# A change to a kernel

A Trainium2 kernel in raw Bass. Each change is traced through the code before it is run; then its result is given, and at the end why.

## The inputs

From the reference program:

~~~python
D_MODEL = 1024
BATCH = 1
SEQ = 256
DEPTH = 1
CTX_LEN = 256
GRID_W = 64
POOL_WINDOWS = (2, 4, 8, 16)
POOL_GROUPS = len(POOL_WINDOWS)
POOL_GROUP_DIM = 128
POOL_WIDTH = POOL_GROUPS * POOL_GROUP_DIM
GLA_HEADS = 4
GLA_DK = D_MODEL // 2
GLA_DV = D_MODEL
GLA_HK = GLA_DK // GLA_HEADS
GLA_HV = GLA_DV // GLA_HEADS
GLA_GATE_RANK = 16
GLA_GATE_NORMALIZER = 16.0
GLA_CHUNK = 64
N_BRANCHES = 2
IN_WIDTHS = (POOL_WIDTH, GLA_DK, GLA_DK, GLA_DV, GLA_DV, N_BRANCHES * D_MODEL, 2 * GLA_GATE_RANK)
IN_SPLITS = tuple(int(s) for s in np.cumsum(IN_WIDTHS)[:-1])
D_IN = int(sum(IN_WIDTHS))
N_GROUPS = 4
EXPERTS_PER_GROUP = 8
N_EXPERTS = N_GROUPS * EXPERTS_PER_GROUP
TOP_K_IN_GROUP = 2
D_EXPERT = D_MODEL // 2
MOD_CHUNKS = 6
EPS = 1e-6
DEPTH_2 = 2
CHUNK = 64
RMS_EPS = 1e-6
DN_WIDTH = D_MODEL // 2
DN_DHEAD = 128
DN_HEADS = DN_WIDTH // DN_DHEAD
DN_CONV = 4
SA_WIDTH = D_MODEL // 4
SA_DHEAD = 64
SA_HEADS = SA_WIDTH // SA_DHEAD
SA_DKV = SA_DHEAD
IDX_HEADS = 4
def setup_inputs(seed=0):
    out = dict(first_inputs(seed))
    for name, value in second_inputs(seed + 1).items():
        if name != "x":
            out[name + "_2"] = value
    return out
def setup_inputs(seed=0):
    import zlib
    import numpy as np
    out = dict(_drawn_inputs(seed))
    spreads = {}
    factors = {'router_grp_b': 8.0,
     'router_exp_b': 4.342,
     'hg_lb_2': 8.0,
     'hg_norm_2': 10.397,
     'gla_onorm_g': 2.914,
     'dn_norm_2': 5.892,
     'g_ffn_post_2': 3.044}
    for name, (base, spread) in spreads.items():
        noise = np.random.default_rng([zlib.crc32(name.encode()), seed]).standard_normal(out[name].shape)
        drawn = base * np.exp(spread * noise) if base else spread * noise
        out[name] = jnp.asarray(drawn.astype(out[name].dtype))
    for name, factor in factors.items():
        out[name] = (out[name] * factor).astype(out[name].dtype)
    return out
~~~

## The kernel

This version passes the check below. Parts that the changes do not touch are left out, as marked.

~~~python
from contextlib import ExitStack
import numpy as np
import concourse.bass as bass
from concourse import mybir
ALU = mybir.AluOpType
ACT = mybir.ActivationFunctionType
F32 = mybir.dt.float32
I32 = mybir.dt.int32
AX = mybir.AxisListType
P = 128
D = 1024
T = 256
KT = D // P
TT = T // P
# ... lines 15 to 31 left out
SLOTS = 64
FEW = 32
FIXED, LARGE = 8, 8
VISITS, GATHERS = 16, 12
PAIRS = N_EXP // 2
# ... lines 37 to 107 left out
    offs, arrs, at = {}, [], 0
# ... lines 109 to 126 left out
    at = 0
# ... lines 128 to 132 left out
def build(nc, W, out):
    offs, _ = constants()
    ctx = ExitStack()
    with ctx:
# ... lines 137 to 157 left out
        xT = sb("xT", [P, KT, T])
# ... lines 159 to 172 left out
        PS = ctx.enter_context(nc.psum_tensor("PS", [P, 8, 512], F32))
# ... lines 174 to 184 left out
        ml = [sem(f"expert_in{i}") for i in range(6)]
        w1_read, w3_read, y_full = sem("w1_read"), sem("w3_read"), sem("y_full")
# ... lines 187 to 192 left out
        def S(name):
            return sem(name)
# ... lines 195 to 197 left out
            def bank(self, pe, key):
                b = self.banks[len(self.at) % len(self.banks)]
                if bank_uses[b]:
                    pe.wait_ge(psum_free[b], bank_uses[b])
                bank_uses[b] += 1
                units_done[0] += 1
                self.at[(self.layer, key)] = (units_done[0], b, bank_uses[b])
                return b
# ... lines 206 to 221 left out
        ph1, ph2, ph3 = Phase(range(1, 8)), Phase(range(4, 8)), Phase([4, 5, 6, 7, 0, 1, 2, 3])
        def th(t):
            return slice(t * P, (t + 1) * P)
# ... lines 225 to 362 left out
        ytok = A2.take(D)
        PT = A2.take(T)
        hid_few = hid.rearrange("p f s -> p (f s)")[:, 0:4 * SLOTS].rearrange("p (f s) -> p f s", f=4)
# ... lines 366 to 404 left out
        sc3 = A3.take(KT, T)
# ... lines 406 to 506 left out
        g2b = A3.view[:, 15360:15360 + KT * P].rearrange("p (k c) -> p k c", k=KT)
# ... lines 508 to 518 left out
        at = 0
# ... lines 520 to 559 left out
        MOD_SLABS = ((0, 1), (2, 3), (4, 5), (6, 7))
        for n, after in enumerate((("u", 0), ("gate", 0), ("gate", 1), ("gate", 3))):
            ks = MOD_SLABS[n]
# ... lines 563 to 591 left out
        LATE_BASE = loaded1[1] + 32 * (T // FEW)
# ... lines 593 to 621 left out
        def _(pe):
# ... lines 623 to 651 left out
            def modulation(h, ns):
                for n in ns:
                    src, arrived, count = first_place(h, n)
                    pe.wait_ge(arrived, count)
                    for k in range(2):
                        for j in range(4):
                            last = mm(PS[32 * j:32 * (j + 1), 0, T * h:T * (h + 1)], csil[:, 2 * n + k, :],
                                      src[:, k, j // 2, (j % 2) * T:(j % 2 + 1) * T],
                                      start=(n == 0 and k == 0), stop=(n == FIRST_PIECES - 1 and k == 1),
                                      skip_group_check=True)
# ... lines 662 to 859 left out
            for h in range(GH):
                for n, group in enumerate(KV_UNITS):
# ... lines 862 to 876 left out
                for t in range(TT):
                    place = slice(t * 256, (t + 1) * 256)
                    mm(PS[:, b, place], scT[:, h, t, :], vtok[:, 2 + t, h * 256:(h + 1) * 256], start=(t == 0),
                       stop=False, skip_group_check=True)
                    for d in range(2):
                        for c in (2 * t, 2 * t + 1):
# ... lines 883 to 885 left out
                            last = mm(PS[r, b, place], qd[:, d, h, c * CH:(c + 1) * CH], st, start=False,
                                      stop=(c == NCH - 1 and d == 1), skip_group_check=True)
# ... lines 888 to 914 left out
            def out_steps(step):
                for j in range(2):
# ... lines 917 to 921 left out
                    elif step == "two":
# ... lines 923 to 944 left out
                    for i in range(2):
                        for k in range(4):
                            last = mm(PS[:, ph1.place((bank, "wo", j)), th(i)], w4[:, k, th(i)], b4[:, k, :],
                                      start=(step in ("one", "two", "five") and i == 0 and k == 0),
                                      stop=(step in ("two", "four", "three") and i == 1 and k == 3), skip_group_check=True)
# ... lines 950 to 984 left out
            def clear(banks):
                for z in banks:
                    mm(PS[:, z, :], ytok[:, 0:P], ytok[:, 0:512], start=True, stop=True)
# ... lines 988 to 992 left out
            mm(PS[:, b, 0:32], C("before"), m32[0][:, 0], start=True, stop=False, skip_group_check=True)
            for o in (32, 64):
                mm(PS[:, b, o:o + 32], C("ones"), m32[0][:, 0], start=False, stop=False, skip_group_check=True)
            clear(range(2, 3))
            pe.wait_ge(S("routing"), 2)
            mm(PS[:, b, 64:96], C("ones"), m32[0][:, 1], start=False, stop=False, skip_group_check=True)
            mm(PS[:, b, 32:64], C("before"), m32[0][:, 1], start=False, stop=True, skip_group_check=True).then_inc(psum_full, 1)
            clear(range(3, 4))
            rounds = pe.alloc_register("rounds")
# ... lines 1002 to 1009 left out
            def scatter(f):
                return mm(PS[:, f // 2, (f % 2) * T:(f % 2 + 1) * T], ytok[:, f * P:(f + 1) * P], PT,
                          start=False, stop=False, skip_group_check=True)
            def expert_slab(s, k):
                return ring[:, s, :].rearrange("p (k n) -> p k n", k=k)
            def weight_rows(e, j, k, spare):
# ... lines 1016 to 1019 left out
                return expert_slab(2 * j + e, KT)[:, k, :]
# ... lines 1021 to 1026 left out
            def visit(i, m, spare, first=False):
# ... lines 1028 to 1030 left out
                for j in range(2):
                    for e in range(2):
                        if j and e and spare:
                            pe.wait_ge(lent_in, i * 8 * len(fourth_parts) + LENT_BASE)
                        elif j and e:
                            pe.wait_ge(ml[3], i * 8 + 8)
                        elif j and spare:
                            pe.wait_ge(wm[2], i * 8 + SPARE_W3_BASE)
                        elif j:
                            pe.wait_ge(ml[2], i * 8 + 8)
                        elif spare:
                            pe.wait_ge(wm[e], i * 8 + SPARE_BASE[e])
                        else:
                            pe.wait_ge(ml[e], i * 8 + 8)
# ... lines 1045 to 1054 left out
                    last.then_inc(w3_read if j else w1_read, 1)
                if not first:
                    pe.wait_ge(S("y_lo"), i - 1)
                    pe.wait_ge(S("y_hi"), i - 1)
# ... lines 1059 to 1064 left out
                if not first:
                    for f in range(KT):
                        last = scatter(f)
# ... lines 1068 to 1071 left out
                for e in range(2):
                    pe.wait_ge(ml[4 + e], i * 16)
                if spare:
                    pe.wait_ge(early_half, loaded1[2] + 64)
                for n, f in [(n, f) for f in range(4) for n in range(2)] if first else [(n, f) for n in range(2) for f in range(4)]:
                    for e in range(2):
                        last = mm(PS[e * SLOTS:(e + 1) * SLOTS, 6 + n, :], hid[:, f, e * SLOTS:(e + 1) * SLOTS],
                                  expert_slab(4 + e, 4)[:, f, n * 512:(n + 1) * 512], start=(f == 0), stop=(f == 3))
                    if first and f == 1 and n:
                        last.then_inc(half_read, 1)
                    if f == 3:
                        last.then_inc(y_full if n else S("y_half"), 1)
            def small_visit(i, m, h, more=True, late=None):
                few = lambda g, e: slice(g * SLOTS + e * FEW, g * SLOTS + (e + 1) * FEW)
# ... lines 1086 to 1088 left out
                for j in range(2):
                    for e in range(2):
                        if j and e and h:
                            pe.wait_ge(lent_in, i * 8 * len(fourth_parts) + LENT_BASE)
                        elif j and e:
                            pe.wait_ge(ml[3], i * 8 + 8)
                        elif j and h:
                            pe.wait_ge(wm[2], i * 8 + SPARE_W3_BASE)
                        elif j:
                            pe.wait_ge(ml[2], i * 8 + 8)
                        elif h:
                            pe.wait_ge(wm[e], i * 8 + SPARE_BASE[e])
                        else:
                            pe.wait_ge(ml[e], i * 8 + 8)
                        if j and h == 0 and e == 0:
                            pe.wait_ge(S("pt_ready"), m - 1)
                        for k in range(KT):
                            for g in range(2):
                                last = mm(PS[few(g, e), 4 + j, 0:256], hg[:, k, few(h, e)],
                                          weight_rows(e, j, k, h)[:, g * 256:(g + 1) * 256],
                                          start=(k == 0), stop=(k == KT - 1))
                    last.then_inc(w3_read if j else w1_read, 1)
                pe.wait_ge(S("y_lo"), i - 1)
                pe.wait_ge(S("y_hi"), i - 1)
                if h == 0:
                    for f in range(KT // 2):
                        scatter(f)
                elif more:
# ... lines 1117 to 1124 left out
                if h == 0:
                    for f in range(KT // 2, KT):
                        last = scatter(f)
                    last.then_inc(S("scattered"), 1)
                else:
                    weights_turn(m)
                pe.wait_ge(S("hid_ready"), i)
# ... lines 1132 to 1149 stand in the diff
                    ph2.freed(pe, ("h2t", 1, g))
                gather(m0)
                for key in (("route", 1), "rank"):
                    ph2.freed(pe, key)
                pe.wait_ge(S("rounds_ready"), 1)
                pe.reg_load(rounds, rounds_i[0:1, 0:1])
                visit(i0, m0, False, first=True)
                with pe.Fori(0, 3) as p:
                    visit(pe.snap(r * VISITS + p * 2 + 2), pe.snap(r * GATHERS + p * 2 + 2), True)
                    visit(pe.snap(r * VISITS + p * 2 + 3), pe.snap(r * GATHERS + p * 2 + 3), False)
                visit(pe.snap(r * VISITS + 8), pe.snap(r * GATHERS + 8), True)
                with pe.Fori(0, 3) as q:
                    m = pe.snap(r * GATHERS + q + 9)
                    small_visit(pe.snap(r * VISITS + q * 2 + 9), m, 0)
                    small_visit(pe.snap(r * VISITS + q * 2 + 10), m, 1)
                m9 = pe.snap(r * GATHERS + GATHERS)
                small_visit(pe.snap(r * VISITS + 15), m9, 0)
                i9 = pe.snap(r * VISITS + 16)
                pe.wait_ge(S("rounds_ready"), 2)
                late = pe.value_load(late_halves[0:1, 0:1], min_val=LATE_BASE + 64 - 32 * (T // FEW), max_val=LATE_BASE + 32)
                small_visit(i9, m9, 1, more=False, late=pe.snap(late + r * 32))
                pe.wait_ge(S("y_lo"), i9)
                pe.wait_ge(S("pt_ready"), m9)
                for f in range(KT):
# ... lines 1174 to 1192 stand in the diff
                pe.wait_ge(ll[i % 3], total3[i % 3] * ph3.layer + loads3[i])
                return ring[:, i % 3, 0:k * n].rearrange("p (k n) -> p k n", k=k)
            def by_feature(w, key, c0, ntile, rhs, K=KT):
                for g in range(0, ntile, 2):
                    tiles(ph3, (key, g // 2), [(half(i), lambda k, f=g + i: w[:, k, c0 + f * P:c0 + (f + 1) * P], rhs)
# ... lines 1198 to 1203 left out
            def turn(key, parts):
                b = ph3.bank(pe, key)
                for i, v in enumerate(parts):
                    last = nc.tensor.transpose(PS[:, b, i * P:(i + 1) * P], v, C("ident"))
                last.then_inc(psum_full, 1)
            for l in range(LAYERS):
# ... lines 1210 to 1229 left out
                def key_part(b, t):
                    for k in range(KT):
                        last = mm(PS[:, b, th(t)], w[:, k, BK0 - BQ0:TOK0], ready[t](k), start=(k == 0), stop=(k == KT - 1))
                    if t:
                        last.then_inc(psum_full, 1)
# ... lines 1235 to 1240 stand in the diff
                query_part(b_bq, w, 0, range(1))
                if l:
                    tail_sums[0]()
                query_part(b_bq, w, 0, range(1, 2))
                w_qi = slab3("bi", n=T)
# ... lines 1246 to 1263 left out
                for t in range(TT):
                    pairs_by_rows("is", qi, kii, t)
# ... lines 1266 to 1271 left out
                def mix_step(unit, step):
# ... lines 1273 to 1279 left out
                    elif step == "two":
                        w4, b4 = raw(0, 1), rows(1, 0)
                    elif step == "five":
# ... lines 1283 to 1285 left out
                    elif step == "six":
# ... lines 1287 to 1290 left out
                    elif step == "seven":
                        pe.wait_ge(S("held_copied"), mix_held(unit, "six"))
                        w4, b4 = mix_sums[unit][0], mix_rows[2]
                    elif step == "three":
# ... lines 1295 to 1300 left out
                    for i in range(2):
                        for k in range(4):
                            last = mm(PS[:, ph3.place((bank, unit)), th(i)], w4[:, k, th(i)], b4[:, k, :],
                                      start=(step in ("one", "two", "five") and i == 0 and k == 0),
                                      stop=(step in ("two", "three", "four") and i == 1 and k == 3), skip_group_check=True)
# ... lines 1306 to 1319 left out
                for i, m in enumerate(("incl", "blk")):
# ... lines 1321 to 1336 left out
                for g in range(4):
                    pe.wait_ge(S("qkv_steps"), due("qkv_steps", g // 2 + 1))
                    tiles(ph3, ("l2", g), [(half(i), lambda k: C("ones"), lambda k, f=2 * g + i: sc3[:, f, :])
# ... lines 1340 to 1435 left out
                for n in range(NCH):
# ... lines 1437 to 1463 left out
                    elif n == 1:
# ... lines 1465 to 1469 left out
                for par, ns in ((0, (0, 2)), (1, (1,))):
                    tiles(ph3, ("hS", par), [
# ... lines 1472 to 1474 left out
                        for j, n in enumerate(ns) for i in range(2)], 1)
# ... lines 1476 to 1478 left out
                for i in range(DNH):
                    for n in range(NCH):
                        o, r_ = (TT * i + n // 2) * CH, chunk(n % 2)
                        mm(PS[:, b_oa[n % 2], o:o + CH], u[r_, n // 2, i, :], QK[r_, i, n // 2, :],
                           start=(i == 0 and n < 2), stop=False, skip_group_check=True)
                for i in range(DNH):
                    for n in range(1, NCH):
                        o = (TT * i + n // 2) * CH
                        last = mm(PS[:, b_oa[n % 2], o:o + CH], Sd[n - 1][:, i, :], eG[:, i, n * CH:(n + 1) * CH],
                                  start=False, stop=(i == DNH - 1 and n >= NCH - 2), skip_group_check=True)
# ... lines 1489 to 1494 left out
                def attended(j, tiles_):
                    w = slab3("out", j)
                    for i in tiles_:
                        for k in (4, 5):
                            mm(PS[:, b_out[j], th(i)], w[:, k, th(i)], cat[:, k, th(0)], start=(i == 0 and k == 4), stop=False,
                               skip_group_check=True)
# ... lines 1501 to 1503 left out
                for g in range(2):
                    for i in range(2):
                        last = mm(PS[:, b_oam[g], half(i)], C("ones"), sc3[:, 2 * g + i, :], start=True, stop=True)
# ... lines 1507 to 1509 left out
                for i in range(2):
                    for n in range(1, NCH):
                        o = (i * TT + n // 2) * CH
                        mm(PS[:, b_oc[n % 2], o:o + CH], Sh[:, n - 1, i, :], eB[:, i, n * CH:(n + 1) * CH],
                           start=(i == 0 and n <= 2), stop=False, skip_group_check=True)
# ... lines 1515 to 1618 left out
                for j in range(FIRST_SUMMED, FFT // 2):
# ... lines 1620 to 1627 left out
                    if j == 3 and l + 1 == LAYERS:
                        pe.wait_ge(S("x_new"), due("x_new", 4))
                        for g in range(2):
                            turn(("xt", g), [xT[:, 4 * g + k, th(1)] for k in range(4)])
# ... lines 1632 to 1640 left out
                def down_product(name, s):
# ... lines 1642 to 1647 left out
                    elif name == "four":
                        w4, b4 = down_quarter(s, 1, 1), down_tokens(s, 4)
                    elif name == "three":
# ... lines 1651 to 1655 left out
                    for i in range(4):
                        for k in range(2):
                            last = mm(PS[:, b, th(i)], w4[:, k, th(i)], b4[:, k, :], start=(s == 0 and i == 0 and k == 0),
                                      stop=(s == DOWN_SUMMED - 1 and i == 3 and k == 1), skip_group_check=True)
                    last.then_inc(S("sum_products"), 1)
                for name, s in order[[n for n, _ in enumerate(order) if order[n] == ("one", "d0")][0]:]:
# ... lines 1662 to 1675 left out
                def out_turned(t, g, b):
                    pe.wait_ge(S("x_new"), due("x_new", 5 + 2 * t + g))
                    for k in range(4):
                        last = nc.tensor.transpose(PS[:, b, th(k)], xT[:, 4 * g + k, th(t)], C("ident"))
# ... lines 1680 to 1698 left out
            def scaled_turned(ks):
                pe.wait_ge(S("f_scaled"), ks[-1] // 2 + 1)
                for k in ks:
                    last = nc.tensor.transpose(PS[:, b_ft[k // 4], th(k % 4)], fT[:, k, th(1)], C("ident"))
                return last
            def token_sums(ks):
                pe.wait_ge(S("sq_f"), due("sq_f", 9 + ks[-1] // 2))
                for k in ks:
# ... lines 1707 to 1714 left out
        def _(sp):
            early = offs["one"][0] + 1
            sp.dma_start(cst[:, 0:early], W["consts"][:, 0:early]).then_inc(consts_in, 16)
            for s, name in enumerate(("ctx", "x")):
# ... lines 1719 to 1726 left out
            def key_half(h):
                ks = slice(KT // 2 * h, KT // 2 * (h + 1))
                sp.dma_start(slot(0)[:, ks], SL1[0][2][:, ks]).then_inc(wl[0] if h else first_keys_in, 16)
# ... lines 1730 to 1732 left out
            for n in range(FIRST_PIECES):
                if n == 2:
                    ph1.read(sp, ("xT", 3))
# ... lines 1736 to 1738 left out
            for i, (name, j, src) in enumerate(SL1[1:], 1):
                if i < 3:
                    sp.wait_ge(S("mod_read"), 2 * i)
                else:
# ... lines 1743 to 1754 left out
                    elif SL1[i - 3][0:2] in SEVEN:
                        sp.wait_ge(S("sum_products"), seven_products(SL1[i - 3][0:2], 7))
                        sp.wait_ge(S("weights_summed"), seven_sums(SL1[i - 3][0:2], 4))
                    elif SL1[i - 3][0] == "mod":
# ... lines 1759 to 1772 left out
            def fetch(s, src, k):
                sp.dma_start(ring[:, s, :].rearrange("p (k n) -> p k n", k=k), src).then_inc(ml[s], 16)
# ... lines 1775 to 1811 left out
            rounds = sp.value_load(rounds_i[0:1, 0:1], min_val=1, max_val=T // FEW)
            visits = sp.snap(rounds * PAIRS)
# ... lines 1814 to 1818 left out
            def refill(v, spare, now, following):
                sp.wait_ge(w1_read, v)
# ... lines 1821 to 1825 left out
                sp.wait_ge(w3_read, v)
                second_matrices_to_come(spare, following)
                sp.wait_ge(y_full, v)
# ... lines 1829 to 1837 left out
            def first_refill(now, following):
# ... lines 1839 to 1841 left out
                sp.wait_ge(w1_read, 1)
                for e in range(2):
                    fetch_half(e, source("moe_w1", following[e]), 1, ml[e])
                sp.wait_ge(w3_read, 1)
# ... lines 1846 to 1849 left out
                sp.wait_ge(y_full, 1)
                for e in range(2):
                    fetch_half(4 + e, source("moe_w2", now[e]), 1, ml[4 + e])
            def late_refill(v, n, now, following):
# ... lines 1854 to 1858 left out
                sp.wait_ge(w3_read, v)
# ... lines 1860 to 1862 left out
                sp.wait_ge(y_full, v)
                if n == 2:
                    for part in range(2):
                        for e in range(2):
                            fetch_half(4 + e, source("moe_w2", now[e]), part, late_half if part else ml[4 + e])
# ... lines 1868 to 1874 left out
            sp.sem_inc(late_half, 32 * (T // FEW))
# ... lines 1876 to 1878 left out
            with sp.Fori(1, sp.snap(rounds * (PAIRS // 2) - 2)) as q:
                for n in range(2):
                    v = sp.snap(q * 2 + 1 + n)
                    refill(v, n == 1, expert_pair(v), expert_pair(sp.snap(q * 2 + 2 + n)))
            sp.wait_ge(S("rounds_ready"), 2)
            lv = sp.value_load(late_visit[0:1, 0:1], min_val=PAIRS - 3, max_val=T // FEW * PAIRS - 3)
            for n in range(3):
                v = sp.snap(lv + n)
                late_refill(v, n, expert_pair(v), expert_pair(sp.snap(lv + n + 1)) if n < 2 else None)
# ... lines 1888 to 1897 stand in the diff
                        if before in last_unit3:
                            ph3.read(sp, last_unit3[before])
                        elif SL3[before][0] in MIXED:
                            sp.wait_ge(S("sum_products"), mix_at(SL3[before][0], MIX_ORDER[SL3[before][0]][6]))
                        elif SL3[before][0] == "up":
# ... lines 1903 to 1905 left out
                        elif SL3[before][1] < DOWN_SUMMED:
# ... lines 1907 to 1912 left out
                    for q, (wn, r0, r1, c0, c1, o) in enumerate(parts):
# ... lines 1914 to 1928 left out
        def _(act):
# ... lines 1930 to 1939 left out
            for n, (dst, src) in enumerate(PARAMS[0:N_FIRST]):
# ... lines 1941 to 1945 left out
            act.sem_inc(S("silu_c"), 1)
            log_exp_table()
            act.wait_ge(x_in, 32)
            A(xn[:, 0, 0, :], xraw[:, 0, 0, :], ACT.Square, accum_out=token_rstd[:, 0:1])
            A(xn[:, 1, 0, :], xraw[:, 1, 0, :], ACT.Square, accum_out=token_rstd[:, 2:3]).then_inc(S("squares"), 1)
# ... lines 1951 to 1977 left out
            for n, (bank, at, tile, j) in enumerate((("vA", 1, 0, 0), ("vD", 5, 2, 1), ("vA", 7, 0, 1))):
# ... lines 1979 to 2045 left out
            for h in range(GH):
# ... lines 2047 to 2050 left out
                A(osq[h], by_tile, ACT.Square).then_inc(psum_free[b], 1)
# ... lines 2052 to 2055 left out
            def seven_copies(key):
                n = SEVEN.index(key)
                for m, (bank, product, dst) in enumerate((("A", 1, seven_place(key, 0, 0)), ("A", 3, seven_place(key, 0, 1)),
# ... lines 2059 to 2078 left out
            def squares_of_x1(t):
                for j in range(2):
                    act.wait_ge(S("x1_new"), 2 * t + j + 1)
                    A(h2n[:, 4 * j:4 * j + 4, th(t)], xT[:, 4 * j:4 * j + 4, th(t)], ACT.Square).then_inc(S("sq2"), 1)
# ... lines 2083 to 2104 left out
            rounds = act.alloc_register("rounds")
            def gathered_low(i):
                act.wait_ge(S("gathered"), act.snap(i * 2 - 1))
                A(hg[:, 0:4, :], PS[:, 6, :].rearrange("p (k s) -> p k s", k=4), ACT.Copy).then_inc(S("hg_lo"), 1)
            def visit(i, m):
                act.wait_ge(w1_read, i)
# ... lines 2111 to 2114 left out
                act.wait_ge(S("y_half"), i)
                A(ytok[:, 0:512], PS[:, 6, :], ACT.Copy).then_inc(S("y_lo"), 1)
            def small_visit(i, m, h, more=True):
                rows = slice(h * SLOTS, (h + 1) * SLOTS)
                act.wait_ge(w1_read, i)
# ... lines 2120 to 2123 left out
                A(hid_few.rearrange("p f s -> p (f s)"), PS[:, 4, 0:256], ACT.Copy).then_inc(S("hid_ready"), 1)
                act.wait_ge(S("y_half"), i)
                A(ytok[rows, 0:512], PS[rows, 6, :], ACT.Copy).then_inc(S("y_lo"), 1)
            with act.Fori(0, rounds) as r:
                gathered_low(act.snap(r * GATHERS + 1))
                act.wait_ge(S("rounds_ready"), 1)
                act.reg_load(rounds, rounds_i[0:1, 0:1])
                with act.Fori(0, 8) as p:
                    visit(act.snap(r * VISITS + p + 1), act.snap(r * GATHERS + p + 1))
                with act.Fori(0, 3) as q:
                    m = act.snap(r * GATHERS + q + 9)
                    small_visit(act.snap(r * VISITS + q * 2 + 9), m, 0)
                    small_visit(act.snap(r * VISITS + q * 2 + 10), m, 1)
                m9 = act.snap(r * GATHERS + GATHERS)
# ... lines 2138 to 2153 stand in the diff
                ph3.layer = l
                def rs3(view, n, key, width=T):
                    b = ph3.read(act, key)
                    return rsqrt_mean(view, n, PS[:, b, 0:width], b, lambda e: ph3.freed(e, key))
                def rs3_all(view, parts):
                    for i, (n, key) in enumerate(parts):
# ... lines 2160 to 2182 left out
                for t in range(TT):
                    for par in range(2):
                        if t:
                            act.wait_ge(S("relu_used"), due("relu_used", par + 1))
                        evac(("is", t, par), relu[:, par], ACT.Relu)
# ... lines 2188 to 2204 left out
                for q_ in range(2):
# ... lines 2206 to 2208 left out
                    A(sc3[:, four, :], cs[:, four, :], ACT.Square).then_inc(S("qkv_steps"), 1)
# ... lines 2210 to 2281 left out
                A(sc3[:, 0:4, :], cat[:, 0:4, :], ACT.Square).then_inc(S("mixer_squares"), 1)
# ... lines 2283 to 2286 left out
                A(sc3[:, 6:8, :], cat[:, 6:8, :], ACT.Square).then_inc(S("mixer_squares"), 1)
                rs3(fT[:, 4:6, :].rearrange("p k t -> p (k t)"), 64, "ocm", 512).then_inc(S("oam_ready"), 1)
                def squares_of(key, t, parts):
                    b = ph3.read(act, key)
                    A(fsq[:, parts, th(t)], PS[:, b, :].rearrange("p (k c) -> p k c", c=P), ACT.Square)\
                        .then_inc(S("sq_f"), 1)
                def squares_of_down(g, t):
                    act.wait_ge(S("first_copied"), due("first_copied", 4 * t + g + 1))
                    A(fsq[:, 2 * g:2 * g + 2, th(t)], fT[:, 2 * g:2 * g + 2, th(t)], ACT.Square).then_inc(S("sq_f"), 1)
                def squares_of_x(n, t):
                    for i in range(2):
                        act.wait_ge(S("x_new"), due("x_new", n + i))
                        A(sc3[:, 4 * i:4 * i + 4, th(t)], xT[:, 4 * i:4 * i + 4, th(t)], ACT.Square)\
# ... lines 2300 to 2375 left out
                for g in range(4):
                    if g == 3 and l + 1 == LAYERS:
# ... lines 2378 to 2380 left out
                        act.sem_inc(S("out_copied"), 1)
# ... lines 2382 to 2390 left out
        def _(dve):
# ... lines 2392 to 2400 left out
            def x_copied(kps):
                for kp in kps:
                    b = ph1.read(dve, ("xT", kp))
                    V.tensor_copy(xT[:, 2 * kp:2 * kp + 2, :], PS[:, b, :].rearrange("p (k t) -> p k t", k=2))\
# ... lines 2405 to 2610 left out
            for h in range(GH):
# ... lines 2612 to 2632 left out
                elif h == 1:
# ... lines 2634 to 2685 left out
            dve.sem_inc(S("og_ready"), 1)
# ... lines 2687 to 2705 left out
            def out_weight_sums(j, ns):
                i, to = where1[("wo", j)], out_weights[j]
                (a11, a12), (a21, a22) = [[seven_quarter(("wo", j), v, k) for k in range(2)] for v in range(2)]
                for n in ns:
                    if n == 1:
                        dve.wait_ge(wl[i % 3], before1[i % 3] + 16 * (i // 3 + 1))
                    elif n % 2 == 0:
# ... lines 2713 to 2724 left out
            for j in range(2):
# ... lines 2726 to 2734 left out
                late = seven_place(unit, 1, 1)
                V.tensor_tensor(late, late, gates(10 + o)[:, :, th(1)], ALU.mult)
# ... lines 2737 to 2750 left out
            def x1_part(step, j):
# ... lines 2752 to 2757 left out
                for i in range(2):
                    k = 4 * j + 2 * v + i
                    ins = V.scalar_tensor_tensor(xT[:, k, th(t)], PS[:, b, th(i)], mod(2, 0, k), xT[:, k, th(t)],
                                                 ALU.mult, ALU.add)
                ins.then_inc(S("fourth_read") if step in READS else psum_free[b], 1)
            def x1_done(t, j):
# ... lines 2764 to 2768 left out
                dve.sem_inc(S("x1_new"), 1)
# ... lines 2770 to 2774 left out
            def h2_norm(t):
                dve.wait_ge(S("rstd2_ready"), t + 1)
                for k in range(KT):
                    V.scalar_tensor_tensor(h2n[:, k, th(t)], xT[:, k, th(t)], ada[:, 2, k:k + 1], rstd2[:, th(t)],
# ... lines 2779 to 2809 left out
            V.memset(ytok[:, 0:512], 0.0).then_inc(S("zeroed"), 1)
# ... lines 2811 to 2827 left out
            dve.sem_inc(S("route_arg"), 1)
# ... lines 2829 to 2840 left out
            V.tensor_scalar(many, PS[:, b, 64 + FIXED:96], float(FEW), None, ALU.is_gt)
# ... lines 2842 to 2853 left out
            def spread(v, four):
                return v[:, :, four].unsqueeze(3).broadcast_to([P, TT, 4, FEW])
            def masks_of_four(four):
                V.tensor_tensor(by_four(sel), C("iota")[:, 0:FEW].unsqueeze(1).unsqueeze(1).broadcast_to([P, TT, 4, FEW]),
# ... lines 2858 to 2867 left out
            link(V.tensor_tensor(m1[6], m1[5], m1[3], ALU.mult))
            link(V.tensor_tensor(m32[5], m32[2], m1[5].unsqueeze(2).broadcast_to([P, TT, N_EXP]), ALU.mult))
            link(V.tensor_tensor(m32[6], m32[4], m1[6].unsqueeze(2).broadcast_to([P, TT, N_EXP]), ALU.mult))
            link(V.tensor_tensor(weights_at[:, :, 0:FIXED], m32[5][:, :, 0:FIXED], m32[6][:, :, 0:FIXED], ALU.add))
            V.tensor_scalar(ranks, m32[7], -1.0, None, ALU.add)
            V.tensor_tensor(weights, m32[5], m32[6], ALU.add).then_inc(S("rounds_ready"), 1)
# ... lines 2874 to 2879 stand in the diff
                V.tensor_tensor(order_at, across(key[:, 0:sorted_n]), along(key[:, 0:sorted_n]), ALU.is_gt)\
                    .then_inc(S("rank_steps"), 1)
                dve.wait_ge(S("rank_steps"), dve.snap(r * 4 + 1))
                V.tensor_reduce(place_of[:, 0:sorted_n], order_at, AX.X, ALU.add).then_inc(S("rank_steps"), 1)
                dve.wait_ge(S("rank_steps"), dve.snap(r * 4 + 2))
# ... lines 2885 to 2893 left out
            def gathered_high(m):
                dve.wait_ge(S("gathered"), dve.snap(m * 2))
                V.tensor_copy(hg[:, 4:8, :], PS[:, 7, :].rearrange("p (k s) -> p k s", k=4)).then_inc(S("hg_hi"), 1)
            def hidden(i):
                dve.wait_ge(S("s1_ready"), i)
                dve.wait_ge(w3_read, i)
                V.tensor_tensor(hidt.rearrange("p (k q) -> p q k", k=4), s1.rearrange("p (q k) -> p q k", k=4),
                                PS[:, 5, :].rearrange("p (q k) -> p q k", k=4), ALU.mult).then_inc(S("hidt_ready"), 1)
            def hidden_few(i):
                dve.wait_ge(S("s1_ready"), i)
                dve.wait_ge(w3_read, i)
# ... lines 2905 to 2907 left out
            def weights_turned(m):
                dve.wait_ge(S("pt_turned"), m)
                dve.wait_ge(S("scattered"), m)
                V.tensor_copy(PT, PS[:, 5, 0:T]).then_inc(S("pt_ready"), 1)
            def y_high(i, to=slice(0, P), src=slice(0, P)):
                dve.wait_ge(y_full, i)
                V.tensor_copy(ytok[to, 512:1024], PS[src, 7, :]).then_inc(S("y_hi"), 1)
# ... lines 2915 to 2922 left out
            def four(i0, m, following):
# ... lines 2924 to 2927 left out
                if following is not None:
# ... lines 2929 to 2931 left out
                if following is not None:
                    gathered_high(m + 1)
                weights_turned(m)
                if following is not None:
# ... lines 2936 to 2938 left out
            with dve.Fori(0, rounds) as r:
                m0 = dve.snap(r * GATHERS + 1)
# ... lines 2941 to 2943 left out
                with dve.Fori(0, FIXED // 2 - 1) as p:
                    pair(dve.snap(r * VISITS + p + 1), dve.snap(r * GATHERS + p + 1), bass.ds(p * 2 + 2, 2), masks, weigh)
                dve.wait_ge(S("routing"), 4)
                with dve.Fori(0, LARGE // 2) as p:
                    pair(dve.snap(r * VISITS + p + FIXED // 2), dve.snap(r * GATHERS + p + FIXED // 2),
                         bass.ds(p * 2 + FIXED, 2), masks, weigh)
                pair(dve.snap(r * VISITS + 8), dve.snap(r * GATHERS + 8), slice(first_few, first_few + 4),
                     masks_of_four, weigh_four)
                with dve.Fori(0, 3) as q:
                    four(dve.snap(r * VISITS + q * 2 + 9), dve.snap(r * GATHERS + q + 9), bass.ds(q * 4 + first_few + 4, 4))
                four(dve.snap(r * VISITS + 15), dve.snap(r * GATHERS + GATHERS), None)
                V.tensor_scalar(ranks_at[:, :, 0:first_few], ranks_at[:, :, 0:first_few], -float(SLOTS), None, ALU.add)\
                    .then_inc(S("rank_steps"), 1)
                V.tensor_scalar(ranks_at[:, :, first_few:], ranks_at[:, :, first_few:], -float(FEW), None, ALU.add)\
# ... lines 2958 to 2968 stand in the diff
                    if k % 4 == 3:
                        ins.then_inc(S("x2_new"), 1)
            v2 = lambda v: v.rearrange("p (j t) -> p j t", j=2)
            for l in range(LAYERS):
                ph3.layer = l
                def norm(name, t, at):
                    a = row_at(ROWS_B, name)
                    for k in range(KT):
                        V.scalar_tensor_tensor(hT[:, k, th(t)], xT[:, k, th(t)], colsL[:, at, a + k:a + k + 1], rs[:, th(t)],
                                               ALU.mult, ALU.mult).then_inc(S("h_ready3"), 1)
                if l == 0:
                    for t in range(TT):
                        dve.wait_ge(S("x2_new"), 2 * t + 2)
                        dve.wait_ge(S("rs0_ready"), t + 1)
                        for k in range(KT):
                            V.scalar_tensor_tensor(hT[:, k, th(t)], xT[:, k, th(t)], gmix[:, k:k + 1], rs[:, th(t)],
# ... lines 2985 to 3021 left out
                def index_scores(t):
                    n = 0
                    for par in range(2):
                        ph3.freed(dve, ("is", t, par))
# ... lines 3026 to 3051 left out
                dve.sem_inc(S("conv_ready"), 1)
# ... lines 3053 to 3057 left out
                dve.sem_inc(S("Gc_ready"), 1)
# ... lines 3059 to 3070 left out
                dve.sem_inc(S("conv_ready"), 1)
# ... lines 3072 to 3105 left out
                dve.sem_inc(S("conv_ready"), 1)
# ... lines 3107 to 3110 left out
                dve.sem_inc(S("MT_ready"), 1)
# ... lines 3112 to 3118 left out
                def mix_add(unit, n):
# ... lines 3120 to 3123 left out
                    if bank:
# ... lines 3125 to 3128 left out
                        dve.sem_inc(S("fourth_read"), 1)
# ... lines 3130 to 3134 left out
                for t in range(TT):
# ... lines 3136 to 3140 left out
                    dve.sem_inc(S("kvb_ready"), 1)
# ... lines 3142 to 3176 left out
                for t in range(TT):
# ... lines 3178 to 3181 left out
                    dve.sem_inc(S("kvb_ready"), 1)
                for lv in range(1, 6):
# ... lines 3184 to 3193 left out
                    if l == 0 and lv < 5:
                        dve.wait_ge(S("rsf_ready"), 1)
                        for k in (2 * lv - 2, 2 * lv - 1):
                            ins = V.scalar_tensor_tensor(xT[:, k, :], xT[:, k, :], colA("final_norm_g", k), rsf, ALU.mult,
# ... lines 3198 to 3205 left out
                for v_, size in enumerate((64, 32, 16)):
# ... lines 3207 to 3219 left out
                def levels_scaled(levels):
                    flat = lambda v: v.rearrange("p i t -> p (i t)")
                    for side, v in enumerate((cq, kc)):
# ... lines 3223 to 3428 left out
                def whole(t):
                    for g in range(4):
# ... lines 3431 to 3435 left out
                        dve.sem_inc(S("first_copied"), 1)
# ... lines 3437 to 3449 left out
            for g in range(4):
                if g == 3:
# ... lines 3452 to 3454 left out
                    dve.sem_inc(S("out_copied"), 1)
# ... lines 3456 to 3460 left out
                dve.sem_inc(S("first_copied"), 1)
# ... lines 3462 to 3473 left out
        def _(pool):
# ... lines 3475 to 3484 left out
            nc.gpsimd.tensor_tensor(gmix, gf, colsL[:, 0, 0:KT], ALU.mult).then_inc(S("g2_ready"), 1)
            nc.gpsimd.tensor_scalar(g2e, g2e, EPS, None, ALU.add).then_inc(S("g2_ready"), 1)
# ... lines 3487 to 3503 left out
            pool.sem_inc(S("routing"), 1)
            pool.wait_ge(S("g2_ready"), 3)
            nc.gpsimd.tensor_copy(g2b, g2e.unsqueeze(2).broadcast_to([P, KT, P])).then_inc(S("g2_ready"), 1)
            for t in range(TT):
                for i in range(2):
                    pool.wait_ge(S("sq3"), 2 * t + i + 1)
# ... lines 3510 to 3512 left out
                    pool.sem_inc(S("part_sums"), 1)
# ... lines 3514 to 3613 left out
~~~

## The check

Each version is built for the chip and then run in the instruction-level simulator with its race detector on. The run must end, and the outputs must be finite and agree with the reference within bounds. A version can fail by a data race, a semaphore race, a deadlock, NaN or inf, wrong values, a read of memory that it has not written, or a refusal by the build. The simulator fills memory that was never written with NaN and refuses most reads of bytes that still belong to an earlier tile.

## Change 1, to the kernel above

~~~diff
--- before.py
+++ after.py
@@ -1132,18 +1132,19 @@
                 if h and more:
                     pe.wait_ge(S("hg_lo"), m + 1)
                     pe.wait_ge(S("hg_hi"), m + 1)
-                for f in range(4):
-                    if f == 0:
-                        for e in range(2):
-                            pe.wait_ge(ml[4 + e], i * 16)
-                    elif f == 2 and late is not None:
+                for e in range(2):
+                    pe.wait_ge(ml[4 + e], i * 16)
+                in_turn = [(f, n) for f in range(4) for n in range(2)]
+                if late is not None:
+                    in_turn[4:] = [(f, n) for n in range(2) for f in (2, 3)]
+                for at, (f, n) in enumerate(in_turn):
+                    if at == 4 and late is not None:
                         pe.wait_ge(late_half, late)
-                    for n in range(2):
-                        for e in range(2):
-                            last = mm(PS[few(1 - h if n else h, e), 6 + n, :], hid_few[:, f, e * FEW:(e + 1) * FEW],
-                                      expert_slab(4 + e, 4)[:, f, n * 512:(n + 1) * 512], start=(f == 0), stop=(f == 3))
-                        if f == 3:
-                            last.then_inc(y_full if n else S("y_half"), 1)
+                    for e in range(2):
+                        last = mm(PS[few(1 - h if n else h, e), 6 + n, :], hid_few[:, f, e * FEW:(e + 1) * FEW],
+                                  expert_slab(4 + e, 4)[:, f, n * 512:(n + 1) * 512], start=(f == 0), stop=(f == 3))
+                    if f == 3:
+                        last.then_inc(y_full if n else S("y_half"), 1)
             with pe.Fori(0, rounds) as r:
                 i0, m0 = pe.snap(r * VISITS + 1), pe.snap(r * GATHERS + 1)
                 for g in range(2):
@@ -1174,19 +1175,18 @@
                     if f == 4:
                         pe.wait_ge(S("y_hi"), i9)
                     last = scatter(f)
-                    if f == 3:
+                    if f in (1, 3, 5):
                         last.then_inc(S("moe_lo"), 1)
                 last.then_inc(S("scattered"), 1)
             pe.wait_ge(S("g2_ready"), 4)
-            for t in range(TT):
-                b = ph3.bank(pe, ("entry", t))
+            b_entry = [ph3.bank(pe, ("entry", t)) for t in range(TT)]
+            def entry_sums(t):
                 for k in range(KT):
                     if k % 4 == 0:
                         pe.wait_ge(S("sq3"), 2 * t + k // 4 + 1)
-                    last = mm(PS[:, b, 0:P], g2b[:, k, :], sc3[:, k, th(t)], start=(k == 0), stop=(k == KT - 1))
+                    last = mm(PS[:, b_entry[t], 0:P], g2b[:, k, :], sc3[:, k, th(t)], start=(k == 0), stop=(k == KT - 1))
                 last.then_inc(psum_full, 1)
-                if t == 0:
-                    pe.wait_ge(S("x2_new"), 4)
+            entry_sums(0)
             half = lambda i: slice(i * T, (i + 1) * T)
             def slab3(name, j=0, k=KT, n=512):
                 i = where3[(name, j)]
@@ -1235,6 +1235,9 @@
                 b_qi = ph3.bank(pe, ("qi", 0))
                 b_key = ph3.bank(pe, "keys")
                 key_part(b_key, 0)
+                if l == 0:
+                    entry_sums(1)
+                    pe.wait_ge(S("x2_new"), 4)
                 b_tk = ph3.bank(pe, "tk")
                 token_part(b_tk, 0)
                 b_bq = ph3.bank(pe, ("bq", 0))
@@ -1888,10 +1891,10 @@
             for l in range(LAYERS):
                 ph3.layer = l
                 for i, (name, j, parts) in enumerate(SL3):
-                    if l == 0 and i in (0, 2):
-                        sp.wait_ge(w3_read if i else w1_read, visits)
-                        if i:
-                            sp.sem_inc(S("g2_ready"), 1)
+                    if l == 0 and i == 0:
+                        sp.wait_ge(w1_read, visits)
+                        sp.wait_ge(w3_read, visits)
+                        sp.sem_inc(S("g2_ready"), 1)
                     if l or i >= 3:
                         before = (i - 3) % len(SL3)
                         ph3.layer = l - (i < 3)
@@ -2138,16 +2141,21 @@
                 small_visit(act.snap(r * VISITS + 15), m9, 0)
                 small_visit(act.snap(r * VISITS + 16), m9, 1, more=False)
             log_exp_table()
-            for t in range(TT):
-                for i in range(2):
-                    act.wait_ge(S("x2_new"), 2 * t + i + 1)
-                    A(sc3[:, 4 * i:4 * i + 4, th(t)], xT[:, 4 * i:4 * i + 4, th(t)], ACT.Square).then_inc(S("sq3"), 1)
             ph3.layer = 0
-            for t in range(TT):
+            def entry_squares(t, i):
+                act.wait_ge(S("x2_new"), 2 * t + i + 1)
+                A(sc3[:, 4 * i:4 * i + 4, th(t)], xT[:, 4 * i:4 * i + 4, th(t)], ACT.Square).then_inc(S("sq3"), 1)
+            def entry_root(t):
                 b = ph3.read(act, ("entry", t))
                 A(rs[:, th(t)], PS[:, b, 0:P], ACT.Ln, scale=1.0 / D, bias=C("eps_squared")).then_inc(psum_free[b], 1)
                 ph3.freed(act, ("entry", t))
                 A(rs[:, th(t)], rs[:, th(t)], ACT.Exp, scale=-0.5).then_inc(S("rs0_ready"), 1)
+            entry_squares(0, 0)
+            entry_squares(0, 1)
+            entry_squares(1, 0)
+            entry_root(0)
+            entry_squares(1, 1)
+            entry_root(1)
             v2 = lambda v: v.rearrange("p (j t) -> p j t", j=2)
             half = lambda i: slice(i * T, (i + 1) * T)
             for l in range(LAYERS):
@@ -2874,6 +2882,7 @@
             dve.wait_ge(S("rounds_ready"), 1)
             rounds = dve.value_load(rounds_i[0:1, 0:1], min_val=1, max_val=T // FEW)
             dve.sem_inc(S("scattered"), 1)
+            dve.sem_inc(S("moe_lo"), 2)
             across = lambda v: v.unsqueeze(1).broadcast_to([P, sorted_n, sorted_n])
             along = lambda v: v.unsqueeze(2).broadcast_to([P, sorted_n, sorted_n])
             def places(r):
@@ -2958,11 +2967,12 @@
                     .then_inc(S("rank_steps"), 1)
                 dve.wait_ge(S("rank_steps"), dve.snap(r * 4 + 4))
                 masks(slice(0, 2))
-            dve.wait_ge(S("moe_lo"), rounds)
-            for t in range(TT):
-                for k in range(KT):
-                    if t == 0 and k == 4:
+            for t, ks in ((0, (0, 1, 2, 3)), (1, (0, 1)), (0, (4, 5)), (1, (2,)), (0, (6, 7)), (1, (3, 4, 5, 6, 7))):
+                for k in ks:
+                    if t == 0 and k == 6:
                         dve.wait_ge(S("scattered"), dve.snap(rounds * GATHERS + 1))
+                    elif t == 0 and k % 2 == 0:
+                        dve.wait_ge(S("moe_lo"), dve.snap(rounds * 3 + k // 2))
                     o = (k % 2) * T + t * P
                     ins = V.scalar_tensor_tensor(xT[:, k, th(t)], PS[:, k // 2, o:o + P], mod(5, 0, k), xT[:, k, th(t)],
                                                  ALU.mult, ALU.add)
~~~

### Trace

1. The hunks, in order.
- PE `small_visit`: for the `late` visit, (f, n) for f = 2, 3 is reordered; banks 6, 7; `y_half`, `y_full`, `late_half`.
- PE final scatter: `moe_lo` is raised at f = 1, 3, 5 instead of f = 3. Entry banks are taken up front, and only `entry_sums(0)` runs here.
- PE layer 0: `entry_sums(1)` and the `x2_new` 4 wait move behind `key_part(b_key, 0)`.
- SP: the `w1_read` and `w3_read` waits and the `g2_ready` increment all move to i = 0.
- ACT: `entry_root(0)` moves ahead of `entry_squares(1, 1)`; `sq3`, `rs0_ready`.
- DVE: `sem_inc(S("moe_lo"), 2)` is added before the rounds loop.
- DVE: new (t, k) order for the `xT` update from banks 0 to 3; `moe_lo`, `scattered`, `x2_new`.

2. Late visit order. The first four entries are (0,0), (0,1), (1,0), (1,1), then the `late_half` wait at `at == 4`, then (2,0), (3,0), (2,1), (3,1). Bank 6 gets f = 0..3 and bank 7 gets f = 0..3, with `start` at f = 0 in each. The two e write `few(g, e)`, 32 partitions each, so they lie in separate quadrants. `y_half` fires at (3,0) and `y_full` at (3,1), once each. After `y_half` ACT reads bank 6 while PE writes only bank 7. The wait still precedes the first use of f = 2. Other visits keep the old order.

3. `moe_lo` counts. DVE adds 2 once, and PE adds 3 per round. With R rounds the value is 2 + 3(R−1) = 3R−1 before the last scatter. It then becomes 3R after f = 1, 3R+1 after f = 3, and 3R+2 after f = 5. The waits are `rounds * 3 + k // 2`: k = 0 needs 3R, k = 2 needs 3R+1, k = 4 needs 3R+2. For R = 1 these are 3, 4, 5, met from 2 by the three PE increments. For R = 2 round one leaves 5, and the waits are 6, 7, 8.

Can different increments meet a wait? The DVE `sem_inc` precedes the waits on DVE's own stream. It also precedes the loop work (`weights_turned`, `y_high`) that PE needs before its scatter. The PE increments sit on matmuls, and the Trainium skill, "PSUM — Partial Sum Buffer", states that matmuls start and complete in program order. Each wait value therefore has one meeting increment, and k = 6 uses the unchanged `scattered` wait.

4. Bank conflicts on the `xT` update. `scatter(f)` writes bank f // 2, so bank 0 is complete after f = 1, bank 1 after f = 3, bank 2 after f = 5 and bank 3 after f = 7. DVE reads bank k // 2.
- (0,0), (0,1): bank 0 after 3R, while PE writes banks 1 to 3.
- (0,2), (0,3): bank 1 after 3R+1.
- (1,0), (1,1): bank 0, already covered.
- (0,4), (0,5): bank 2 after 3R+2.
- (1,2): bank 1.
- (0,6), (0,7): bank 3 after `scattered`.
- (1,3..7): all banks complete.

All 16 pairs (t, k) appear once, and no read shares a bank with a live write.

5. `x2_new` meaning. It is raised at `k % 4 == 3`: (0,3), (0,7), (1,3), (1,7), giving 1, 2, 3, 4. Count 1 must cover t = 0, k 0..3; count 2 t = 0, k 4..7; count 3 t = 1, k 0..3; count 4 t = 1, k 4..7. In each case the members of the group are issued before the raising instruction, for example (1,0), (1,1), (1,2) before (1,3). The ACT waits `2 * t + i + 1` keep their meaning.

6. PE reuse of banks 0 to 3. `ph3` hands out [4, 5, 6, 7, 0, 1, 2, 3]. Entry 0 takes 4, entry 1 takes 5, `b_qi` takes 6 and `b_key` takes 7, then `b_tk` takes 0, if no allocation lies in the left-out lines. `key_part(b_key, 0)` now runs before the `x2_new` 4 wait, writing bank 7. DVE's last read of bank 7 is `y_high(i9)`, and PE waited on `y_hi` ≥ i9 at f = 4. `b_tk` is written after `pe.wait_ge(S("x2_new"), 4)`, which closes the reuse of bank 0. The placement of the wait directly before `b_tk` agrees with this numbering.

7. Unit numbers. `bank()` records `units_done` at allocation, and readers wait on `psum_full` for that number; the reader code is left out. Both entries were allocated first before and are so now. Between `entry_sums(0)` and `entry_sums(1)` stand `key_part(b_key, 0)`, which raises `psum_full` only `if t`, and the bare `b_qi` allocation. So `psum_full` still rises for entry 0, then entry 1. Lines 1210 to 1229 are left out.

8. Deadlock test. PE: `entry_sums(0)` needs `sq3` 1, 2. `key_part` at t = 0 needs `hT` for t = 0, which needs `rs0_ready` 1 and `x2_new` 2. ACT: three squares need `x2_new` 1 to 3, then `entry_root(0)` needs entry 0, then the fourth square raises `sq3` 4. PE `entry_sums(1)` needs `sq3` 3, 4, and `entry_root(1)` follows. DVE raises `x2_new` 4 before any `rs0_ready` wait. The chain entry 0, root 0, `hT` t = 0, keys, entry 1, root 1, `hT` t = 1 has no cycle. It also requires that the slab used by `key_part` arrive without entry 1.

9. SP. Slot 0 is now loaded after both `w1_read` and `w3_read` reach `visits`, which is stricter than before. Slots 1 and 2 follow in SP's order, so the wait removed at i = 2 is covered by the one at i = 0. `g2_ready` rises once, after the same `w3_read` wait as before; `w3_read` comes from PE's last visit, which needs nothing from these loads. Pool waits for 3, copies `g2b` and raises 4, and PE waits for 4. The slab of step 8 depends on nothing later.

10. ACT neighbours. `entry_root(0)` writes `rs[:, th(0)]` with Ln, waits through `ph3.freed`, then applies Exp in place. DVE may now read `rs[:, th(0)]` and `xT` while ACT squares `xT` into `sc3[:, 4:8, th(1)]`; both engines only read `xT`. `sc3` for t = 1 is read later by PE than before. Its next printed writer, the `qkv_steps` squares, follows `entry_root(1)` on ACT, which waits for entry 1. ACT reads bank 4 while PE writes bank 7 or 5. DVE's writes of `hT` t = 0 come after all bank 0 to 3 reads in its own stream. The placement of `rs` and `hT` in the arena is left out.

11. Weighing. No fault follows from the printed lines: counts, banks and wait chains close. The riskiest new access is DVE's early read of banks 0 to 2 during the last scatter, closed by `dve.wait_ge(S("moe_lo"), dve.snap(rounds * 3 + k // 2))`. Next is `key_part` ahead of the `x2_new` 4 wait, closed by the `y_hi` wait on bank 7. The remaining risk lies in left-out allocation and reader lines. The version is expected to pass.

Verdict before the run: it passes the check (chance of passing: 77 in 100).

### Result

The version passed the check. It also gave the right result on a Trainium2 chip.

## Why change 1 passed

A near version failed with a data race:

~~~text
PsumBankConflict: PSUM bank conflict (core 0): DVE READ(PS) and the earlier PE WRITE(PS) both use PSUM bank 0, partitions 0-31, and nothing orders them: the earlier instruction is PE instruction #2438 and engine DVE is only synchronized with PE instructions through #2432.
Prior Instruction I-2425 :  PE Matmult out=[dt.float32@PS_set+384:[[4096, 128], [1, 128]]] in=[dt.float32@arena_set+9856:[[22100, 128], [1, 128]], dt.float32@arena_set+8832:[[22100, 128], [1, 128]]] start_tensor_calc=False stop_tensor_calc=False tile_size=(128, 128) tile_position=(0, 0) 
[cut]
~~~

From that version to this one:

~~~diff
--- before.py
+++ after.py
@@ -1172,13 +1172,10 @@
                 pe.wait_ge(S("y_lo"), i9)
                 pe.wait_ge(S("pt_ready"), m9)
-                for t in range(TT):
-                    for f in range(KT):
-                        if t == 0 and f == 4:
-                            pe.wait_ge(S("y_hi"), i9)
-                        o = (f % 2) * T + t * P
-                        last = mm(PS[:, f // 2, o:o + P], ytok[:, f * P:(f + 1) * P], PT[:, th(t)], start=False, stop=False,
-                                  skip_group_check=True)
-                        if t == 0 and f % 4 == 3:
-                            last.then_inc(S("moe_lo"), 1)
+                for f in range(KT):
+                    if f == 4:
+                        pe.wait_ge(S("y_hi"), i9)
+                    last = scatter(f)
+                    if f in (1, 3, 5):
+                        last.then_inc(S("moe_lo"), 1)
                 last.then_inc(S("scattered"), 1)
             pe.wait_ge(S("g2_ready"), 4)
@@ -2886,4 +2883,5 @@
             rounds = dve.value_load(rounds_i[0:1, 0:1], min_val=1, max_val=T // FEW)
             dve.sem_inc(S("scattered"), 1)
+            dve.sem_inc(S("moe_lo"), 2)
             across = lambda v: v.unsqueeze(1).broadcast_to([P, sorted_n, sorted_n])
             along = lambda v: v.unsqueeze(2).broadcast_to([P, sorted_n, sorted_n])
@@ -2970,11 +2968,10 @@
                 dve.wait_ge(S("rank_steps"), dve.snap(r * 4 + 4))
                 masks(slice(0, 2))
-            dve.wait_ge(S("moe_lo"), dve.snap(rounds * 2 - 1))
-            for t in range(TT):
-                for k in range(KT):
-                    if t == 0 and k == 4:
-                        dve.wait_ge(S("moe_lo"), dve.snap(rounds * 2))
-                    elif t and k == 0:
+            for t, ks in ((0, (0, 1, 2, 3)), (1, (0, 1)), (0, (4, 5)), (1, (2,)), (0, (6, 7)), (1, (3, 4, 5, 6, 7))):
+                for k in ks:
+                    if t == 0 and k == 6:
                         dve.wait_ge(S("scattered"), dve.snap(rounds * GATHERS + 1))
+                    elif t == 0 and k % 2 == 0:
+                        dve.wait_ge(S("moe_lo"), dve.snap(rounds * 3 + k // 2))
                     o = (k % 2) * T + t * P
                     ins = V.scalar_tensor_tensor(xT[:, k, th(t)], PS[:, k // 2, o:o + P], mod(5, 0, k), xT[:, k, th(t)],
~~~

The weak place is DVE's early read of banks 0 to 2 during the last scatter. The Trainium skill, "PSUM — Partial Sum Buffer", states that two engines on one bank × quadrant collide even on disjoint columns. The message applies the same rule.

`scatter(f)` writes all `T` columns at once, so bank `f // 2` is finished after f = 1, 3, 5, 7. `moe_lo` is seeded with 2 and gains 3 a round, so it stands at 3R−1 before the last scatter. The wait `rounds * 3 + k // 2` is met at f = 1, 3, 5 for k = 0, 2, 4, and `scattered` covers bank 3.

The near version scattered by `t` and released DVE at `rounds * 2 - 1`, after t = 0, f = 3. PE then returned to bank 0 for t = 1. The message's write, `PS_set+384` with 128 columns, is `o = (f % 2) * T + t * P` = 256 + 128, so f = 1, t = 1. It is #2438, six past #2432, which matches four matmuls for f = 4..7 and two for t = 1. The DVE read is likely k = 0, t = 0, columns 0 to 127.

The near version on a chip: not run. By that page an overlap would raise `PSUM_COLLISION`.

The trace in hindsight. Steps 3 and 4 decided it. They matched each `moe_lo` value (3R, 3R+1, 3R+2) to the last write of a whole bank, which is the point the near version broke.

One sentence of step 10 does not hold by the chain of step 8: PE does not write bank 7 or 5 while ACT reads bank 4. `key_part(b_key, 0)` needs `hT` for t = 0, which waits for `rs0_ready` 1, raised only after that read, and `entry_sums(1)` follows `key_part`. Step 1 also lists the `w1_read` wait as moved, but it already stood at i = 0. Neither slip changes the verdict.

Several places rested on left-out lines, among them the bank numbering in step 6 (`b_key` 7, `b_tk` 0), the `psum_full` unit order in step 7, the waits inside `ready[t]` assumed in step 8, and the arena placement of `rs` and `hT` in step 10. The pass settles for the check that these give no conflict, misordered unit or cycle; the chip run adds a right result.

To carry over. When a reader of PSUM is released earlier, inside a sequence of matmuls, check that the increment it waits on follows the last write to that whole bank × quadrant, not merely to the columns it reads, or that every later write there waits for the reader. Recount the semaphore per loop round, seed included.
